# Final norm: reciprocal root kept in PSUM for the Vector engine's output chunks, with a Scalar copy for the Pool engine's chunks

A Trainium2 kernel in raw Bass, reviewed for correctness before it was run.

## The reference

~~~python
import jax, jax.numpy as jnp
from jax import lax
import numpy as np
D_MODEL = 1024
BATCH = 1
SEQ = 512
DEPTH = 1
DEC_BATCH = 1
DEC_SEQ = 64
PAST_LEN = 256
CHUNK = 64
GLA_HEADS = 4
GLA_DK = 64
GLA_DV = 128
GLA_LOWRANK = 16
GLA_TAU = 16.0
GLA_BLOCK = 16
ATT_HEADS = 8
ATT_KV_HEADS = 2
ATT_HD = 64
IDX_HEADS = 4
IDX_DIM = 64
TOPK_MAX = 256
D_FF = 2816
EPS = 1e-6
GLA_QK = GLA_HEADS * GLA_DK
GLA_V = GLA_HEADS * GLA_DV
ATT_Q = ATT_HEADS * ATT_HD
ATT_KV = ATT_KV_HEADS * ATT_HD
MIX_WIDTH = GLA_V + ATT_Q
IN_WIDTH = 2 * GLA_QK + GLA_V + GLA_LOWRANK + GLA_V + ATT_Q + 2 * ATT_KV + IDX_HEADS * IDX_DIM + IDX_DIM + IDX_HEADS
kernel_name = 'hybrid_gla_dsa_macaron_stream_step'
def _split_points():
    sizes = (GLA_QK, GLA_QK, GLA_V, GLA_LOWRANK, GLA_V, ATT_Q, ATT_KV, ATT_KV, IDX_HEADS * IDX_DIM, IDX_DIM, IDX_HEADS)
    pts, acc = [], 0
    for s in sizes[:-1]:
        acc += s
        pts.append(acc)
    return pts
def _alibi_slopes():
    return jnp.asarray([2.0 ** (-8.0 * (h + 1) / ATT_HEADS) for h in range(ATT_HEADS)], jnp.float32)
def _rmsnorm(x, g):
    xf = x.astype(jnp.float32)
    y = xf * lax.rsqrt(jnp.mean(xf * xf, axis=-1, keepdims=True) + EPS)
    return (y * g.astype(jnp.float32)).astype(x.dtype)
def _swiglu(h, w_gate, w_up, w_down):
    return (jax.nn.silu(h @ w_gate) * (h @ w_up)) @ w_down
def _gla_recurrence(q, k, v, log_a, s0):
    B, L, H, _ = q.shape
    DV = v.shape[-1]
    C = GLA_BLOCK
    pad = (-L) % C
    f32 = jnp.float32
    padw = ((0, 0), (0, pad), (0, 0), (0, 0))
    q, k, v, log_a = (jnp.pad(t.astype(f32), padw) for t in (q, k, v, log_a))
    n = (L + pad) // C
    def to_blocks(t):
        return t.reshape(B, n, C, H, t.shape[-1]).transpose(1, 0, 3, 2, 4)
    qb, kb, vb, gb = (to_blocks(t) for t in (q, k, v, log_a))
    bb = jnp.cumsum(gb, axis=3)
    causal = jnp.tril(jnp.ones((C, C), dtype=bool))
    def step(S, blk):
        qc, kc, vc, bc = blk
        tot = bc[:, :, -1:, :]
        q_dec = qc * jnp.exp(bc)
        k_dec = kc * jnp.exp(-bc)
        k_end = kc * jnp.exp(tot - bc)
        A = jnp.where(causal, jnp.einsum('bhtk,bhsk->bhts', q_dec, k_dec), 0.0)
        o = jnp.einsum('bhtk,bhkv->bhtv', q_dec, S) + jnp.einsum('bhts,bhsv->bhtv', A, vc)
        S = S * jnp.exp(tot)[:, :, 0, :, None] + jnp.einsum('bhsk,bhsv->bhkv', k_end, vc)
        return S, o
    sT, ob = lax.scan(step, s0.astype(f32), (qb, kb, vb, bb))
    o = ob.transpose(1, 0, 3, 2, 4).reshape(B, n * C, H, DV)[:, :L]
    return o, sT
def _gla_mixer(gq, gk, gv, ga, gr, w_a2, b_a, g_gla, s0):
    B, L, _ = gq.shape
    q = gq.reshape(B, L, GLA_HEADS, GLA_DK) * (GLA_DK ** -0.5)
    k = gk.reshape(B, L, GLA_HEADS, GLA_DK)
    v = gv.reshape(B, L, GLA_HEADS, GLA_DV)
    log_a = jax.nn.log_sigmoid((ga @ w_a2 + b_a).astype(jnp.float32)) / GLA_TAU
    log_a = log_a.reshape(B, L, GLA_HEADS, GLA_DK)
    o, sT = _gla_recurrence(q, k, v, log_a, s0)
    o = _rmsnorm(o.astype(gv.dtype), g_gla).reshape(B, L, GLA_V)
    return o * jax.nn.silu(gr), sT.astype(s0.dtype)
def _dsa_block(q, iq, iw, q_pos, k_all, v_all, ik_all, topk):
    B, Q = q.shape[:2]
    Lk = k_all.shape[1]
    f32 = jnp.float32
    k_pos = jnp.arange(Lk, dtype=jnp.int32)
    limit = (q_pos // CHUNK + 1) * CHUNK
    logits = jnp.einsum('bqhd,bld->bqhl', iq.astype(f32), ik_all)
    score = jnp.einsum('bqh,bqhl->bql', iw.astype(f32), jax.nn.relu(logits))
    admissible = k_pos[None, :] < limit[:, None]
    score = jnp.where(admissible[None], score, -jnp.inf)
    _, idx = lax.top_k(score, topk)
    sel_pos = k_pos[idx]
    sel_ok = sel_pos < limit[None, :, None]
    gather = jax.vmap(lambda rows, i: rows[i])
    kg = gather(k_all, idx).astype(f32)
    vg = gather(v_all, idx).astype(f32)
    qg = q.astype(f32).reshape(B, Q, ATT_KV_HEADS, ATT_HEADS // ATT_KV_HEADS, ATT_HD)
    s = jnp.einsum('bqgrd,bqkgd->bqgrk', qg, kg) * (ATT_HD ** -0.5)
    dist = jnp.abs(q_pos[None, :, None] - sel_pos).astype(f32)
    slopes = _alibi_slopes().reshape(ATT_KV_HEADS, ATT_HEADS // ATT_KV_HEADS)
    s = s - slopes[None, None, :, :, None] * dist[:, :, None, None, :]
    s = jnp.where(sel_ok[:, :, None, None, :], s, -jnp.inf)
    p = jax.nn.softmax(s, axis=-1)
    o = jnp.einsum('bqgrk,bqkgd->bqgrd', p, vg)
    return o.reshape(B, Q, ATT_Q).astype(q.dtype)
def _layer(x, c, past_k, past_v, past_ik, s0,
           w_ada, b_ada, g_ffn1, w1_gate, w1_up, w1_down, g_mix, w_in, w_a2, b_a, g_gla,
           g_q, g_k, w_out, g_ffn2, w2_gate, w2_up, w2_down, g_out):
    B, L, _ = x.shape
    P = past_k.shape[1]
    mod = jax.nn.silu(c) @ w_ada + b_ada
    sh1, sc1, gt1, sh2, sc2, gt2, sh3, sc3, gt3 = jnp.split(mod[:, None, :], 9, axis=-1)
    h = _rmsnorm(x, g_ffn1) * (1 + sc1) + sh1
    x = x + 0.5 * gt1 * _swiglu(h, w1_gate, w1_up, w1_down)
    h = _rmsnorm(x, g_mix) * (1 + sc2) + sh2
    z = h @ w_in
    gq, gk, gv, ga, gr, aq, ak, av, iq, ik, iw = jnp.split(z, _split_points(), axis=-1)
    gla_out, sT = _gla_mixer(gq, gk, gv, ga, gr, w_a2, b_a, g_gla, s0)
    q = _rmsnorm(aq.reshape(B, L, ATT_HEADS, ATT_HD), g_q)
    k = _rmsnorm(ak.reshape(B, L, ATT_KV_HEADS, ATT_HD), g_k)
    v = av.reshape(B, L, ATT_KV_HEADS, ATT_HD)
    iq = iq.reshape(B, L, IDX_HEADS, IDX_DIM)
    iw = iw * ((IDX_HEADS * IDX_DIM) ** -0.5)
    k_all = jnp.concatenate([past_k.astype(k.dtype), k], axis=1)
    v_all = jnp.concatenate([past_v.astype(v.dtype), v], axis=1)
    ik_all = jnp.concatenate([past_ik.astype(ik.dtype), ik], axis=1).astype(jnp.float32)
    q_pos = P + jnp.arange(L, dtype=jnp.int32)
    topk = min(TOPK_MAX, (P + L) // 4)
    if L <= CHUNK:
        att = _dsa_block(q, iq, iw, q_pos, k_all, v_all, ik_all, topk)
    else:
        n = L // CHUNK
        def to_chunks(t):
            return t.reshape(B, n, CHUNK, *t.shape[2:]).swapaxes(0, 1)
        att = lax.map(lambda a: _dsa_block(a[0], a[1], a[2], a[3], k_all, v_all, ik_all, topk),
                      (to_chunks(q), to_chunks(iq), to_chunks(iw), q_pos.reshape(n, CHUNK)))
        att = att.swapaxes(0, 1).reshape(B, L, ATT_Q)
    x = x + gt2 * (jnp.concatenate([gla_out, att], axis=-1) @ w_out)
    h = _rmsnorm(x, g_ffn2) * (1 + sc3) + sh3
    x = x + 0.5 * gt3 * _swiglu(h, w2_gate, w2_up, w2_down)
    x = _rmsnorm(x, g_out)
    return x, k, v, ik, sT
def setup_inputs(seed: int = 0) -> dict:
    key = jax.random.key(seed)
    ks = iter(jax.random.split(key, 40))
    f32 = jnp.float32
    def nrm(shape, scale):
        return jax.random.normal(next(ks), shape, f32) * scale
    def gain(shape):
        return 1.0 + 0.02 * jax.random.normal(next(ks), shape, f32)
    D = D_MODEL
    return {
        'x_prompt': nrm((BATCH, SEQ, D), 1.0),
        'x_sample': nrm((DEC_BATCH, DEC_SEQ, D), 1.0),
        'c_prompt': nrm((BATCH, D), 1.0),
        'c_sample': nrm((DEC_BATCH, D), 1.0),
        'cache_k': nrm((DEPTH, DEC_BATCH, PAST_LEN, ATT_KV_HEADS, ATT_HD), 1.0),
        'cache_v': nrm((DEPTH, DEC_BATCH, PAST_LEN, ATT_KV_HEADS, ATT_HD), 1.0),
        'cache_idx_k': nrm((DEPTH, DEC_BATCH, PAST_LEN, IDX_DIM), 1.0),
        'state_gla': nrm((DEPTH, DEC_BATCH, GLA_HEADS, GLA_DK, GLA_DV), 0.5),
        'w_ada': nrm((DEPTH, D, 9 * D), 0.5 * D ** -0.5),
        'b_ada': nrm((DEPTH, 9 * D), 0.02),
        'g_ffn1': gain((DEPTH, D)),
        'w1_gate': nrm((DEPTH, D, D_FF), D ** -0.5),
        'w1_up': nrm((DEPTH, D, D_FF), D ** -0.5),
        'w1_down': nrm((DEPTH, D_FF, D), D_FF ** -0.5),
        'g_mix': gain((DEPTH, D)),
        'w_in': nrm((DEPTH, D, IN_WIDTH), D ** -0.5),
        'w_a2': nrm((DEPTH, GLA_LOWRANK, GLA_QK), GLA_LOWRANK ** -0.5),
        'b_a': nrm((DEPTH, GLA_QK), 0.1),
        'g_gla': gain((DEPTH, GLA_DV)),
        'g_q': gain((DEPTH, ATT_HD)),
        'g_k': gain((DEPTH, ATT_HD)),
        'w_out': nrm((DEPTH, MIX_WIDTH, D), MIX_WIDTH ** -0.5),
        'g_ffn2': gain((DEPTH, D)),
        'w2_gate': nrm((DEPTH, D, D_FF), D ** -0.5),
        'w2_up': nrm((DEPTH, D, D_FF), D ** -0.5),
        'w2_down': nrm((DEPTH, D_FF, D), D_FF ** -0.5),
        'g_out': gain((DEPTH, D)),
    }
def reference(x_prompt, x_sample, c_prompt, c_sample, cache_k, cache_v, cache_idx_k, state_gla,
              w_ada, b_ada, g_ffn1, w1_gate, w1_up, w1_down, g_mix, w_in, w_a2, b_a, g_gla,
              g_q, g_k, w_out, g_ffn2, w2_gate, w2_up, w2_down, g_out):
    yp, ys = x_prompt, x_sample
    Bp = x_prompt.shape[0]
    pk_l, pv_l, pik_l, ps_l = [], [], [], []
    sk_l, sv_l, sik_l, ss_l = [], [], [], []
    empty_k = jnp.zeros((Bp, 0, ATT_KV_HEADS, ATT_HD), x_prompt.dtype)
    empty_ik = jnp.zeros((Bp, 0, IDX_DIM), x_prompt.dtype)
    zero_s = jnp.zeros((Bp, GLA_HEADS, GLA_DK, GLA_DV), state_gla.dtype)
    for l in range(DEPTH):
        params = (w_ada[l], b_ada[l], g_ffn1[l], w1_gate[l], w1_up[l], w1_down[l], g_mix[l], w_in[l],
                  w_a2[l], b_a[l], g_gla[l], g_q[l], g_k[l], w_out[l], g_ffn2[l], w2_gate[l], w2_up[l],
                  w2_down[l], g_out[l])
        yp, k1, v1, i1, s1 = _layer(yp, c_prompt, empty_k, empty_k, empty_ik, zero_s, *params)
        ys, k2, v2, i2, s2 = _layer(ys, c_sample, cache_k[l], cache_v[l], cache_idx_k[l], state_gla[l], *params)
        pk_l.append(k1); pv_l.append(v1); pik_l.append(i1); ps_l.append(s1)
        sk_l.append(k2); sv_l.append(v2); sik_l.append(i2); ss_l.append(s2)
    return (yp, ys,
            jnp.stack(pk_l), jnp.stack(pv_l), jnp.stack(pik_l), jnp.stack(ps_l),
            jnp.stack(sk_l), jnp.stack(sv_l), jnp.stack(sik_l), jnp.stack(ss_l))
_drawn_inputs = setup_inputs
def setup_inputs(seed=0):
    import zlib
    import numpy as np
    out = dict(_drawn_inputs(seed))
    spreads = {}
    factors = {'cache_k': 23.844,
     'state_gla': 3.783,
     'g_ffn1': 8.0,
     'g_gla': 179.603,
     'g_q': 200.0,
     'g_k': 25.048,
     'g_ffn2': 22.531,
     'g_out': 21.742,
     'cache_v': 8.0,
     'cache_idx_k': 6.005}
    for name, (base, spread) in spreads.items():
        noise = np.random.default_rng([zlib.crc32(name.encode()), seed]).standard_normal(out[name].shape)
        drawn = base * np.exp(spread * noise) if base else spread * noise
        out[name] = __import__('jax').numpy.asarray(drawn.astype(out[name].dtype))
    for name, factor in factors.items():
        out[name] = (out[name] * factor).astype(out[name].dtype)
    return out
~~~

## The kernel before

This version passed the check below.

Parts that the change does not touch are left out, as marked.

~~~python
from contextlib import ExitStack
import numpy as np
import concourse.bass as bass
from concourse import mybir
ALU = mybir.AluOpType
ACT = mybir.ActivationFunctionType
F32 = mybir.dt.float32
F32R = mybir.dt.float32r
I32 = mybir.dt.int32
P = 128
D = 1024
KD = D // P
DFF = 2816
NF = DFF // P
NPROMPT = 512
NSAMPLE = 64
T = NPROMPT + NSAMPLE
HALF = T // 2
PAST = 256
LSAMPLE = PAST + NSAMPLE
CREDIT = 2
LAG = 4
SPARE = 2
GLA_HEADS, GLA_DK, GLA_DV, LOWRANK, GBLOCK = 4, 64, 128, 16, 16
TAU = 16.0
HEADS, KV_HEADS, HD = 8, 2, 64
PER_KV = HEADS // KV_HEADS
IDX_HEADS = 4
EPS = 1e-6
TOPK_PROMPT = min(256, NPROMPT // 4)
TOPK_SAMPLE = min(256, LSAMPLE // 4)
INADMISSIBLE = -3.0e38
TAKEN = -3.4e38
DROPPED = -1.0e30
IQ, IK, GA, AK, AV, AQ, GR, GQ, GK, GV = 0, 2, 3, 4, 5, 6, 10, 14, 16, 18
NZ = 22
BESIDE = (9 * KD - 2 * KD) // 2
MIXER_LOADS = 16 * 7
DOWN_PARTS = ((0, 6), (6, 5), (11, 6), (17, 5))
TILES = [(P * i, P, P * (i + 1), TOPK_PROMPT // 8) for i in range(4)] + [(NPROMPT, NSAMPLE, LSAMPLE, TOPK_SAMPLE // 8)]
SAMPLE = 4
ATTENTION_ORDER = (0, SAMPLE, 1, 2, 3)
CONST_AT = {}
# ... lines 44 to 46 left out
NCONST = sum(w for _, w in CONST_AT.values())
FAR = 1.0e30
FARTHEST = 3.4e38
def program(nc, I, O):
    with ExitStack() as ctx:
# ... lines 52 to 148 left out
        acc = ctx.enter_context(nc.psum_tensor("acc", [P, 4, 512], F32))
        aux = ctx.enter_context(nc.psum_tensor("aux", [P, 4, 512], F32))
        def sem(name):
            return ctx.enter_context(nc.semaphore(name))
        def accumulator(b):
            return acc[:, 2 * b:2 * b + 2, 0:HALF]
        def wide(b):
            return aux[:, 2 * b:2 * b + 2, 0:HALF]
        def qk_square(j):
# ... lines 158 to 166 left out
        def mix_lo(k):
            return mixed_lo[k][:, :]
        def halves(ap):
            return ap.rearrange("p (a n) -> p a n", a=2)
        small_in, x_in, mixer_in = sem("small_in"), sem("x_in"), sem("mixer_in")
        units_in = [sem(f"units_in{n}") for n in range(KD)]
        cond_in, cond_row_in, row_made, row_kept, last_square = (
            sem(n) for n in ("cond_in", "cond_row_in", "row_made", "row_kept", "last_square"))
        raw_in = [sem(f"raw_in{n}") for n in range(2)]
        ada_in = [sem(f"ada_in{n}") for n in range(2)]
        rounded, split, used = sem("rounded"), sem("split"), sem("used")
        cond_ready, cond_all_ready, start_sum, ada_step, ada_kept = (
            sem(n) for n in ("cond_ready", "cond_all_ready", "start_sum", "ada_step", "ada_kept"))
        mod_ready, shift_ready = sem("mod_ready"), sem("shift_ready")
        shift_column, xs_rounded, xs_ready, late_used, late_out = (
            sem(n) for n in ("shift_column", "xs_rounded", "xs_ready", "late_used", "late_out"))
        consts_ready, sq_ready, sumsq_ready, ss_ready, rms_ready, rstd_ready, scaled, shifted, h_ready = (
            sem(n) for n in ("consts_ready", "sq_ready", "sumsq_ready", "ss_ready", "rms_ready", "rstd_ready",
                             "scaled", "shifted", "h_ready"))
        silu_ready, g_full, g_rounded, g_ready, x_part, x_added, square_made = (
            sem(n) for n in ("silu_ready", "g_full", "g_rounded", "g_ready", "x_part", "x_added", "square_made"))
        z_ready, mix_rounded, mix_ready = sem("z_ready"), sem("mix_rounded"), sem("mix_ready")
        iw_made, iw_ready, logit_made, relu_ready, logit_used = (
            sem(n) for n in ("iw_made", "iw_ready", "logit_made", "relu_ready", "logit_used"))
        top_found, top_taken = sem("top_found"), sem("top_taken")
        za_made, log_ready, decay_ready, exp_ready, gla_in_ready = (
            sem(n) for n in ("za_made", "log_ready", "decay_ready", "exp_ready", "gla_in_ready"))
        qk_sq, qk_ss, qk_rms, qk_rstd, qk_wide, qk_ready, keys_joined = (
            sem(n) for n in ("qk_sq", "qk_ss", "qk_rms", "qk_rstd", "qk_wide", "qk_ready", "keys_joined"))
        v_turned, v_ready = sem("v_turned"), sem("v_ready")
        v_made, v_kept, k_made, tok_ready, block_ready, attn_even, attn_made, attn_ready, u_made, s_ready, inter_made, o_ready, s_first = (
            sem(n) for n in ("v_made", "v_kept", "k_made", "tok_ready", "block_ready", "attn_even", "attn_made", "attn_ready", "u_made",
                             "s_ready", "inter_made", "o_ready", "s_first"))
        o_within, attn_zero, q_zero, q_apart = sem("o_within"), sem("attn_zero"), sem("q_zero"), sem("q_apart")
        gla_sq, gla_ss, gla_rms, gla_rstd, gla_wide, gla_scaled, gla_done = (
            sem(n) for n in ("gla_sq", "gla_ss", "gla_rms", "gla_rstd", "gla_wide", "gla_scaled", "gla_done"))
        s_made, s_biased, p_exp, pT_made, pT_ready, pv_made, att_ready = (
            sem(n) for n in ("s_made", "s_biased", "p_exp", "pT_made", "pT_ready", "pv_made", "att_ready"))
        inverse_ready, inverse_turned, inverse_kept = (
            sem(n) for n in ("inverse_ready", "inverse_turned", "inverse_kept"))
        y_ready, y_gained, y_pool_ready = sem("y_ready"), sem("y_gained"), sem("y_pool_ready")
        Y_POOL, Y_VECTOR = (1, 3, 6), (0, 2, 4, 5, 7)
        stored, y_stored = sem("stored"), sem("y_stored")
        act_step, vec_step = sem("act_step"), sem("vec_step")
        FFN1, DOWN1, Z0, WOUT, FFN2, DOWN2 = np.cumsum([0, 2 * NF, 4 * KD, NZ, KD, 2 * NF]).tolist()
        SLOTS = len(TILES) * HEADS
        STEPS = T // GBLOCK
        PAIRS = SLOTS // 2
        BESIDE_Z = 12
        FIRST_UNIT = 14
        MIX_ORDER = (4, 5, 6, 7, 0, 1, 2, 3)
        def gla_steps(p):
            return list(range(5 * (p - BESIDE_Z), 5 * (p - BESIDE_Z) + 5)) if p < PAIRS else []
        def addition_place(n):
            return acc[:, 1 + n // 2 % 2 * 2, 2 * P * (n % 2):2 * P * (n % 2 + 1)]
        def pair_of(unit, quarter):
            place_in_order = 4 * (unit - FIRST_UNIT) + quarter - 4
            return (place_in_order // 2, place_in_order % 2) if place_in_order >= 0 else (-1, place_in_order % 2)
        def tile_of(p):
            return ATTENTION_ORDER[p // PER_KV]
        def turned_group(p):
            return (p - 5) // PER_KV if p >= 5 and (p - 5) % PER_KV == 0 else None
        def state_slot(n):
            return (n + n // (NPROMPT // GBLOCK)) % 9
        def first_free(n):
            return n - 7 + n // (NPROMPT // GBLOCK)
        block = ctx.enter_context(nc.Block())
        @block.sync
        def _(sp):
# ... lines 236 to 267 left out
            sp.dma_start(mod[:, :, :], I["b_ada"]).then_inc(small_in, 16)
            sp.dma_start(gains[:, :, :], I["gains"]).then_inc(small_in, 16)
            for n in (1, 2):
                load_units(n)
# ... lines 272 to 303 left out
            for k in range(KD):
                if k in Y_POOL:
                    sp.wait_ge(y_pool_ready, Y_POOL.index(k) + 1)
                else:
                    sp.wait_ge(y_ready, Y_VECTOR.index(k) + 1)
                sp.dma_start(O["yT"][:, k, :], y[:, k, :]).then_inc(y_stored, 16)
            sp.wait_ge(y_stored, 16 * KD)
            sp.wait_ge(stored, 16 * 5)
        @block.gpsimd
        def _(pool):
            pool.sem_inc(split, CREDIT)
            pool.memset(ones[:, :], 1.0).then_inc(consts_ready, 1)
            pool.memset(eps, EPS).then_inc(consts_ready, 1)
            def low_half(u, slot, nk=KD):
                pool.wait_ge(rounded, u + 1)
                pool.tensor_tensor(w_lo[:, slot, 0:nk, :], raw[:, slot, 0:nk, :], w_hi[:, slot, 0:nk, :].bitcast(F32),
                                   ALU.subtract).then_inc(split, 1)
            def ahead(first, down_first, next_size):
# ... lines 322 to 324 left out
                for s in range(4):
                    low_half(down_first - 2 + s, s % 2, KD if s < 2 else DOWN_PARTS[s % 2][1])
                with pool.Fori(0, KD // 2 - 1) as i:
                    for q in range(8):
                        low_half(i * 8 + (down_first + 2 + q), q % 2, DOWN_PARTS[q % 2][1])
# ... lines 330 to 333 left out
            def paired(first, count):
                with pool.Fori(0, count // 2) as i:
                    for s in range(2):
                        low_half(i * 2 + (first + s), s)
# ... lines 338 to 340 left out
            paired(Z0 + 2, NZ - 2)
            pool.wait_ge(gla_in_ready, 2)
            pool.wait_ge(split, Z0 + NZ + CREDIT)
            for r in range(2):
                if r:
                    pool.wait_ge(q_zero, 1)
                rows = slice(GLA_DK * (1 - r), GLA_DK * (2 - r))
                pool.memset(q_half[rows, :, r, :], 0.0).then_inc(q_zero, 1)
            pool.wait_ge(q_zero, 2)
            paired(Z0 + NZ, 2)
            pool.wait_ge(z_ready, NZ + SPARE)
            pool.wait_ge(split, WOUT + 2 + CREDIT)
            pool.memset(attn[:, :, :, :], 0.0).then_inc(attn_zero, 1)
            pool.wait_ge(attn_zero, 1)
            pool.wait_ge(mixer_in, MIXER_LOADS)
            for i, (t0, nt, _, _) in enumerate(TILES):
                for half in range(nt // (4 * GBLOCK)):
                    blocks = slice(4 * half, 4 * half + 4)
                    pool.wait_ge(tok_ready, i + 1)
                    if i:
                        pool.wait_ge(u_made, 4 * i - 2 + 2 * half)
                    pool.tensor_tensor(
                        k_block[0:nt, blocks, :],
                        k_tok[0:nt, :].rearrange("p (o n) -> p o n", o=1).to_broadcast([nt, 4, 2 * P]),
                        c("block", nt)[:, blocks].rearrange("p (n o) -> p n o", o=1).to_broadcast([nt, 4, 2 * P]),
                        ALU.mult).then_inc(block_ready, 1)
            paired(WOUT + 2, KD)
            ahead(FFN2, DOWN2, 0)
            pool.wait_ge(rstd_ready, 8)
            for n, k in enumerate(Y_POOL):
                pool.wait_ge(y_gained, n + 1)
                pool.tensor_tensor(y[:, k, :], y[:, k, :], rstd[:, :], ALU.mult).then_inc(y_pool_ready, 1)
        @block.scalar
        def _(act):
            steps = [0]
            for s in (z_ready, silu_ready):
                act.sem_inc(s, SPARE)
            def settle(ins):
                steps[0] += 1
                ins.then_inc(act_step, 1)
                act.wait_ge(act_step, steps[0])
            def round_unit(n, u, slot, nk=KD):
                act.wait_ge(raw_in[slot], n)
                act.wait_ge(used, u + 1)
                act.activation(w_hi[:, slot, 0:nk, :], raw[:, slot, 0:nk, :], ACT.Copy).then_inc(rounded, 1)
            def round_next(u, slot, nk=KD):
                round_unit(16 * (u // 2 + 1), u, slot, nk)
            def rms(n):
                for half in range(2):
                    act.wait_ge(ss_ready, 2 * n + half + 1)
                    act.activation(rstd[:, HALF * half:HALF * (half + 1)], aux[:, half, 0:HALF], ACT.Sqrt, bias=eps,
                                   scale=1.0 / D).then_inc(rms_ready, 1)
            def unnormed(n, d):
                act.wait_ge(mod_ready, n)
                act.wait_ge(x_added, KD * (n - 1) + d + 1 + SPARE)
                for sample, cols in enumerate((slice(0, NPROMPT), slice(NPROMPT, T))):
                    ins = act.activation(h_hi[:, d, cols], x[:, d, cols], ACT.Copy, scale=mod[:, KD * (3 * n + 1) + d, sample:sample + 1])
                ins.then_inc(xs_rounded, 1)
            def last_squares(n):
                act.wait_ge(x_added, KD * n + SPARE)
                act.wait_ge(sumsq_ready, (KD - 1) * (n + 1) - 1 + SPARE)
                for half in range(2):
                    cols = slice(HALF * half, HALF * (half + 1))
                    act.activation(tmp_b[:, 1, cols], x[:, KD - 1, cols], ACT.Square).then_inc(last_square, 1)
            def norm(n, shift_at):
# ... lines 406 to 413 left out
                for k in range(KD):
                    if n == 0 and k % 2 == 0:
                        act.wait_ge(row_made, k // 2 + 1)
                        act.activation(start_row[0:2, k // 2 % 2, :], aux[0:2, 2 + k // 2 % 2, :], ACT.Copy).then_inc(row_kept, 1)
                        if k == 4:
                            for s in range(2):
# ... lines 420 to 432 left out
            def ffn(n, first, down_first, next_size):
                done = NF * (n - 1)
                def silu(f):
                    act.wait_ge(used, f * 2 + (first + 1 + CREDIT))
                    act.wait_ge(g_full, f + (done + SPARE))
                    act.activation(halves(tmp_a[:, 0, :]), accumulator(0), ACT.Silu).then_inc(silu_ready, 1)
                def silu_late():
                    act.wait_ge(late_out, 3)
# ... lines 441 to 444 left out
                def silu_beside():
                    act.wait_ge(used, first + 3 + CREDIT)
                    act.wait_ge(g_full, 1 + (done + SPARE))
                    act.activation(halves(tmp_a[:, 0, :]), wide(0), ACT.Silu).then_inc(silu_ready, 1)
                act.preload_act_table(ACT.Silu)
                if n == 2:
# ... lines 451 to 500 left out
            def kept_beside(j):
                act.wait_ge(used, Z0 + 2 + j + 1 + CREDIT)
                act.activation(halves(z[:, 2 + j, :]), wide(j), ACT.Copy).then_inc(z_ready, 1)
            def index_weights():
                act.wait_ge(iw_made, 1)
# ... lines 506 to 534 left out
            def values_by_token():
                act.wait_ge(v_turned, 1)
                act.activation(v_prompt[:, :, :], aux[:, 0, :].rearrange("p (i n) -> p i n", i=4), ACT.Copy).then_inc(v_ready, 1)
                act.activation(v_sample[0:NSAMPLE, 2, :], aux[0:NSAMPLE, 1, 0:P], ACT.Copy).then_inc(v_ready, 1)
            def qk_root():
                act.wait_ge(qk_ss, 5)
                act.activation(halves(rstd[0:10, :]), aux[0:10, 2:4, 0:HALF], ACT.Sqrt, bias=eps[0:10, :],
                               scale=1.0 / HD).then_inc(qk_rms, 1)
            def queries_apart():
                act.wait_ge(gla_in_ready, 2)
                for r in range(2):
                    rows = slice(GLA_DK * r, GLA_DK * (r + 1))
                    act.activation(q_half[rows, :, r, :], z[rows, GQ:GQ + 2, :], ACT.Copy).then_inc(q_apart, 1)
            def exponential(m):
                g, kv, r = m // HEADS, m % 2, m // 2 % PER_KV
# ... lines 550 to 557 left out
            def turned(m):
# ... lines 559 to 564 left out
                if rest:
                    act.activation(probs_t[0:rest, m % 4, full, 0:nq], src[0:rest, full, 0:nq], ACT.Copy)
                act.activation(probs_t[:, m % 4, 0:full, 0:nq], src[:, 0:full, 0:nq], ACT.Copy).then_inc(pT_ready, 1)
            def inverse_copied(g):
                _, nq, _, _ = TILES[ATTENTION_ORDER[g]]
# ... lines 570 to 572 left out
                act.activation(inverse_t[:, :, 0:nq], aux[:, 3, :].rearrange("p (r q) -> p r q", r=4)[:, :, 0:nq],
                               ACT.Copy).then_inc(inverse_kept, 1)
            def pair_begun(p):
                if turned_group(p) is not None:
# ... lines 577 to 615 left out
            for u in range(4, NZ):
# ... lines 617 to 620 left out
                act.activation(halves(z[:, u, :]), accumulator(u % 2),
                               ACT.Silu if GR <= u < GR + 4 else ACT.Copy).then_inc(z_ready, 1)
                between(u, 3)
            def kept_values(i):
                _, nt, _, _ = TILES[i]
                act.wait_ge(v_made, i + 1)
                if i >= 2:
                    act.wait_ge(inter_made, 8 * (i - 1))
                act.activation(v_tok[0:nt, i % 2, :], acc[0:nt, 0, :], ACT.Copy).then_inc(v_kept, 1)
            def kept_keys(i):
                _, nt, _, _ = TILES[i]
                act.wait_ge(k_made, i + 1)
                if i:
                    act.wait_ge(block_ready, 2 * i)
                act.activation(k_tok[0:nt, :], acc[0:nt, 0, 0:2 * P], ACT.Copy).then_inc(tok_ready, 1)
            def gla_out(i):
                t0, nt, _, _ = TILES[i]
                act.wait_ge(inter_made, min(8 * (i + 1), STEPS))
                act.activation(z[:, GV:GV + 4, t0:t0 + nt], acc[:, 2, :].rearrange("p (h n) -> p h n", h=4)[:, :, 0:nt],
                               ACT.Copy).then_inc(o_ready, 1)
            def gla_step(n):
                i, b = n // 8, n % 8
# ... lines 643 to 652 left out
            def gla_root(t):
                t0, nt, _, _ = TILES[t]
                sums_of = acc[0:4, 0, 0:nt] if t < SAMPLE else aux[0:4, 0, 0:nt]
                act.wait_ge(gla_ss, t + 1)
                act.activation(rstd[0:4, t0:t0 + nt], sums_of, ACT.Sqrt, bias=eps[0:4, :], scale=1.0 / GLA_DV).then_inc(gla_rms, 1)
            kept_values(0)
            for p in range(BESIDE_Z, PAIRS + 2):
# ... lines 660 to 663 left out
                    pair_ended(p)
                    for n in steps_here:
                        gla_step(n)
                else:
                    for q in range(5):
                        if q == 0:
                            pair_begun(p)
                        if q == 2:
                            pair_ended(p)
                        for n in steps_here[q:q + 1]:
                            gla_step(n)
            act.wait_ge(att_ready, len(TILES))
            for k in range(4, KD):
                act.activation(mix_hi(k), z[:, AQ + k - 4, :], ACT.Copy).then_inc(mix_rounded, 1)
            act.wait_ge(gla_done, len(TILES))
            for k in range(GLA_HEADS):
                act.activation(mix_hi(k), z[:, GV + k, :], ACT.Copy).then_inc(mix_rounded, 1)
            for d in range(KD):
                round_next(WOUT + 2 + d, d % 2)
                if d < KD - 1:
                    unnormed(2, d)
            norm(2, 6 * KD)
            ffn(2, FFN2, DOWN2, 0)
            act.preload_act_table(ACT.Sqrt)
            rms(3)
            for k in Y_POOL:
                act.activation(y[:, k, :], x[:, k, :], ACT.Copy, scale=gains[:, 3, k:k + 1]).then_inc(y_gained, 1)
        @block.tensor
        def _(pe):
            pe.sem_inc(used, CREDIT)
            def product(u, slot, b, operand_hi, operand_lo, ks, first=True, last=True):
                pe.wait_ge(split, u + (1 + CREDIT))
                for n, k in enumerate(ks):
                    for m, (w, a) in enumerate(((w_hi, operand_hi), (w_hi, operand_lo), (w_lo, operand_hi))):
                        for half in range(2):
                            ins = pe.matmul(acc[:, 2 * b + half, 0:HALF], w[:, slot, n, :],
                                            a(k)[:, HALF * half:HALF * (half + 1)],
                                            start=first and n == 0 and m == 0, stop=last and n == len(ks) - 1 and m == 2)
                ins.then_inc(used, 1)
            def product_pair(u, arrived, before, hi, lo, place=acc, order=tuple(range(KD))):
                for step in range(KD + LAG):
                    for b, at_k in ((0, step), (1, step - LAG)):
                        if not 0 <= at_k < KD:
                            continue
                        if at_k == 0:
                            pe.wait_ge(split, u + b + 1 + CREDIT)
                        if b == 0:
                            pe.wait_ge(arrived, before + at_k + 1)
                        k = order[at_k]
                        for m, (w, a) in enumerate(((w_hi, hi), (w_hi, lo), (w_lo, hi))):
                            for half in range(2):
                                ins = pe.matmul(place[:, 2 * b + half, 0:HALF], w[:, b, k, :], a(k)[:, HALF * half:HALF * (half + 1)],
                                                start=at_k == 0 and m == 0, stop=at_k == KD - 1 and m == 2)
                        if at_k == KD - 1:
                            ins.then_inc(used, 1)
            def unnormed_pair(n, u):
                for step in range(KD + LAG):
                    for b, k in ((0, step), (1, step - LAG)):
# ... lines 722 to 729 left out
                        for m, (w, a) in enumerate(((w_hi, h_hi), (w_hi, h_lo), (w_lo, h_hi))):
                            for half, cols in enumerate((slice(0, HALF), slice(HALF, T + 2))):
                                ins = pe.matmul(acc[:, 2 * b + half, 0:HALF + 2 * half], w[:, b, k, :], a[:, k, cols],
                                                start=k == 0 and m == 0, stop=k == KD - 1 and m == 2)
                        if k == KD - 1:
# ... lines 735 to 1101 left out
                for j in range(2):
                    pe.wait_ge(x_added, i * 2 + (KD + j - 1 + SPARE))
                    product(i * 2 + (WOUT + j), j, j, mix_hi, mix_lo, range(KD))
            ffn(2, FFN2, DOWN2)
        @block.vector
        def _(vec):
            steps = [0]
            for s in (x_added, g_full, g_ready, ada_step, ada_kept, sumsq_ready):
                vec.sem_inc(s, SPARE)
            def mark(ins):
                steps[0] += 1
                ins.then_inc(vec_step, 1)
                return steps[0]
            def settle(ins):
                vec.wait_ge(vec_step, mark(ins))
            def modulate(n, scale_at):
                wide = gains[:, n, :].rearrange("p (k o) -> p k o", o=1).to_broadcast([P, KD, 2])
                scales = mod[:, scale_at:scale_at + KD, :]
                vec.scalar_tensor_tensor(scales, scales, 1.0, wide, ALU.add, ALU.mult).then_inc(mod_ready, 1)
                vec.wait_ge(mod_ready, n)
            def half_gate(gate_at):
                gates = mod[:, gate_at:gate_at + KD, :]
                settle(vec.tensor_scalar(gates, gates, 0.5, None, ALU.mult))
            def norm_rstd(n):
                for half in range(2):
                    vec.wait_ge(rms_ready, 2 * n + half + 1)
                    part = rstd[:, HALF * half:HALF * (half + 1)]
                    vec.reciprocal(part, part).then_inc(rstd_ready, 1)
            def scaled_tile(n, k):
                vec.wait_ge(rstd_ready, 2 * n + 2)
                if k >= 3:
                    vec.wait_ge(h_ready, KD * n + k - 2)
                for s, cols in enumerate((slice(0, NPROMPT), slice(NPROMPT, T))):
                    ins = vec.scalar_tensor_tensor(scaled_x[k % 3][:, cols], x[:, k, cols], mod[:, KD * (3 * n + 1) + k, s:s + 1],
                                                   rstd[:, cols], ALU.mult, ALU.mult)
                ins.then_inc(scaled, 1)
            def low_tile(n, k, shift_at):
                vec.wait_ge(shifted, KD * n + k + 1)
                for s, cols in enumerate((slice(0, NPROMPT), slice(NPROMPT, T))):
                    ins = vec.scalar_tensor_tensor(h_lo[:, k, cols], scaled_x[k % 3][:, cols],
                                                   mod[:, shift_at + k, s:s + 1], h_hi[:, k, cols].bitcast(F32),
                                                   ALU.add, ALU.subtract)
                ins.then_inc(h_ready, 1)
            def norm(n, shift_at):
                for k in range(KD + 1):
                    if k < KD:
                        scaled_tile(n, k)
                    if k:
                        low_tile(n, k - 1, shift_at)
            def unnormed_low(n, d):
                vec.wait_ge(xs_rounded, KD * (n - 1) + d + 1)
                for sample, cols in enumerate((slice(0, NPROMPT), slice(NPROMPT, T))):
                    ins = vec.scalar_tensor_tensor(h_lo[:, d, cols], x[:, d, cols], mod[:, KD * (3 * n + 1) + d, sample:sample + 1],
                                                   h_hi[:, d, cols].bitcast(F32), ALU.mult, ALU.subtract)
                ins.then_inc(xs_ready, 1)
            def shift_columns(shift_at):
# ... lines 1158 to 1160 left out
            def late(j, made, out):
                vec.wait_ge(used, made)
                vec.tensor_tensor(halves(out), accumulator(j), halves(rstd[:, :]), ALU.mult)
                vec.tensor_copy(from_shift[:, j, :], acc[:, 2 * j + 1, HALF:HALF + 2]).then_inc(late_out, 1)
            def pair(p):
                vec.wait_ge(ada_kept, p + SPARE)
                for j in range(2):
                    vec.wait_ge(ada_in[j], p * 16 + 16)
                    for s in range(2):
                        vec.wait_ge(ada_step, p * 4 + (2 * j + s + SPARE))
                        vec.tensor_tensor_reduce(unused_products, halves(ada[:, j, :]), halves(cond_all[:, s, :]), 1.0, 0.0,
                                                 ALU.mult, ALU.add, ada_part[:, 2 * j + s:2 * j + s + 1]).then_inc(ada_step, 1)
                vec.wait_ge(ada_step, p * 4 + (4 + SPARE))
                units = mod[:, bass.ds(p * 2 + 2 * KD, 2), :].rearrange("p u s -> p (u s)")
                vec.tensor_tensor(units, units, ada_part, ALU.add).then_inc(ada_kept, 1)
            def add_out(d, b, count, made, squared, gate_at, last_chunk=False):
# ... lines 1177 to 1191 left out
                if last_chunk:
                    for half in range(2):
                        xs = x[:, d, HALF * half:HALF * (half + 1)]
                        vec.tensor_tensor(tmp_b[:, b, HALF * half:HALF * (half + 1)], xs, xs, ALU.mult).then_inc(last_square, 1)
                    return
                xs = x[:, bass.ds(d, 1), :].rearrange("p o n -> p (o n)")
                vec.tensor_tensor(tmp_b[:, b, :], xs, xs, ALU.mult).then_inc(square_made, 1)
                vec.wait_ge(square_made, squared - (KD - 1) + 1)
                vec.wait_ge(sumsq_ready, squared + SPARE)
# ... lines 1201 to 1203 left out
            def ffn(n, added):
                down_first = DOWN1 if n == 1 else DOWN2
                done = NF * (n - 1)
                def hidden(f, up=accumulator(1)):
# ... lines 1208 to 1211 left out
                    vec.wait_ge(g_ready, f + done + SPARE)
                    vec.tensor_tensor(halves(tmp_a[:, 1, :]), halves(tmp_a[:, 0, :]), up, ALU.mult).then_inc(g_full, 1)
                    rounded_hidden(f)
                def hidden_late():
# ... lines 1216 to 1349 left out
            for j, n in enumerate(tiles):
                vec.tensor_tensor(qk_square(j), z[:, n, :], z[:, n, :], ALU.mult).then_inc(qk_sq, 1)
            first_rounds(3)
            vec.wait_ge(qk_rms, 1)
# ... lines 1354 to 1356 left out
            for j, n in enumerate(tiles):
                vec.wait_ge(qk_wide, j + 1)
                vec.scalar_tensor_tensor(halves(z[:, n, :]), halves(z[:, n, :]), gain_k if j == 0 else gain_sloped[:, j - 1:j],
                                         wide(j % 2), ALU.mult, ALU.mult).then_inc(qk_ready, 1)
            vec.wait_ge(qk_ready, 5)
            vec.tensor_copy(kT_sample[:, PAST:LSAMPLE], z[:, AK, NPROMPT:T]).then_inc(keys_joined, 1)
            def gla_inputs():
                vec.wait_ge(exp_ready, 4)
                vec.wait_ge(z_ready, GV + SPARE)
                for j in range(2):
                    mark(vec.scalar_tensor_tensor(z[:, GQ + j, :], z[:, GQ + j, :], GLA_DK ** -0.5, exp_q[:, j, :], ALU.mult, ALU.mult))
                    mark(vec.tensor_tensor(k_dec[:, j, :], z[:, GK + j, :], exp_k[:, j, :], ALU.mult))
                    vec.wait_ge(vec_step, steps[0])
                    vec.tensor_tensor(z[:, GK + j, :], z[:, GK + j, :], exp_end[:, j, :], ALU.mult).then_inc(gla_in_ready, 1)
                vec.wait_ge(gla_in_ready, 2)
                mark(vec.memset(state[:, :, 0, :], 0.0))
# ... lines 1373 to 1419 left out
            def tile_squares(i):
                t0, nt, _, _ = TILES[i]
                vec.wait_ge(o_ready, i + 1)
                vec.tensor_tensor(q_half[:, :, :, t0:t0 + nt].rearrange("p j r n -> p (j r) n"), z[:, GV:GV + 4, t0:t0 + nt],
                                  z[:, GV:GV + 4, t0:t0 + nt], ALU.mult).then_inc(gla_sq, 1)
            def gla_inverse(t):
                t0, nt, _, _ = TILES[t]
                vec.wait_ge(gla_rms, t + 1)
                vec.reciprocal(rstd[0:4, t0:t0 + nt], rstd[0:4, t0:t0 + nt]).then_inc(gla_rstd, 1)
            def gla_finish(t):
                t0, nt, _, _ = TILES[t]
# ... lines 1431 to 1433 left out
                vec.scalar_tensor_tensor(o, o, gain_gla, wide_root.rearrange("p (h n) -> p h n", h=4)[:, :, 0:nt],
                                         ALU.mult, ALU.mult).then_inc(gla_scaled, 1)
                vec.wait_ge(gla_scaled, t + 1)
                vec.tensor_tensor(o, o, z[:, GR:GR + 4, t0:t0 + nt], ALU.mult).then_inc(gla_done, 1)
            def far_scores(m):
                ti, kv, r = tile_of(m // 2), m % 2, m // 2 % PER_KV
# ... lines 1440 to 1456 left out
            def attended(g):
# ... lines 1458 to 1460 left out
                vec.tensor_tensor(z[:, AQ:AQ + 4, t0:t0 + nq], aux[:, 2, :].rearrange("p (r q) -> p r q", r=4)[:, :, 0:nq],
                                  inverse_t[:, :, 0:nq], ALU.mult).then_inc(att_ready, 1)
            selection(SAMPLE)
            for p in range(BESIDE_Z):
# ... lines 1465 to 1501 left out
            gla_finish(3)
            attended(4)
            for at_k, k in enumerate(MIX_ORDER):
                source = z[:, GV + k, :] if k < 4 else z[:, AQ + k - 4, :]
                if at_k == 4:
                    gla_finish(SAMPLE)
                vec.wait_ge(mix_rounded, at_k + 1)
                if at_k >= 4:
                    vec.wait_ge(mix_ready, 4)
                vec.tensor_tensor(mix_lo(k), source, mix_hi(k).bitcast(F32), ALU.subtract).then_inc(mix_ready, 1)
            modulate(2, 7 * KD)
            shift_columns(6 * KD)
            zero_sumsq()
            def mixed_chunk(i, j, last=False):
                add_out(i * 2 + j, j, i * 2 + (KD + j), i * 2 + (WOUT + j + 1 + CREDIT), i * 2 + (2 * (KD - 1) + j),
                        5 * KD, last)
            for i in range(KD // 2):
                for j in range(2):
                    mixed_chunk(i, j, i == KD // 2 - 1 and j == 1)
                    unnormed_low(2, 2 * i + j)
            norm_rstd(2)
            norm(2, 6 * KD)
            vec.wait_ge(stored, 16 * 5)
            ffn(2, 2 * KD)
            norm_rstd(3)
            vec.wait_ge(rstd_ready, 8)
            for k in Y_VECTOR:
                vec.scalar_tensor_tensor(y[:, k, :], x[:, k, :], gains[:, 3, k:k + 1], rstd[:, :], ALU.mult, ALU.mult).then_inc(y_ready, 1)
def constants():
    p = np.arange(P)
    out = np.zeros((P, NCONST), np.float32)
    def put(name, value, rows=P):
        a, w = CONST_AT[name]
        out[0:rows, a:a + w] = np.asarray(value, np.float32).reshape(rows, w)
    put("ident", np.eye(P))
    put("causal", (p[:, None] // GBLOCK == p[None, :] // GBLOCK) & (p[:, None] <= p[None, :]))
    put("block", p[:, None] // GBLOCK == np.arange(8)[None, :])
    put("carry", np.tile(np.arange(T) % GBLOCK != 0, (P, 1)))
    put("dist", np.abs(np.arange(512)[None, :] - 384 - p[:, None]))
    row = np.arange(10)
    tile = np.arange(5)
    belongs = row[None, None, :] == 2 * tile[None, :, None] + p[:, None, None] // HD
    put("qk_sum", belongs)
    put("qk_spread", belongs.transpose(2, 1, 0), 10)
    head = np.arange(4)
    own = np.broadcast_to(head[None, :, None] == head[None, None, :], (P, 4, 4))
    put("gla_sum", own)
    put("gla_spread", own.transpose(2, 1, 0), 4)
    slot_head = PER_KV * (p[:, None] // HD) + np.arange(PER_KV)[None, :]
    put("slope", -(2.0 ** (slot_head + 1)) * HD ** -0.5)
    return out
INPUTS = {
    "x": (P, KD, T), "cond": (P, KD, 2), "cond_row": (1, 2 * D), "b_ada": (P, 9 * KD, 2), "gains": (P, 4, KD), "small": (P, 6), "const": (P, NCONST),
    "w_ada_units": (KD // 2, P, KD, 4 * P), "w_ada_rows": (7 * KD, P, D), "w_in": (NZ, P, D), "w_a2": (LOWRANK, 2 * P),
    "w_out": (KD, P, D), "w1_gate": (NF, P, D), "w1_up": (NF, P, D), "w1_down": (KD, P, DFF),
# ... lines 1557 to 1559 left out
OUTPUTS = {"yT": (P, KD, T), "kT": (P, T), "vT": (P, T), "ikT": (HD, T), "state_prompt": (P, 2, GLA_DV),
           "state_sample": (P, 2, GLA_DV)}
def laid_out(v):
# ... lines 1563 to 1577 left out
    out["small"] = np.stack([np.tile(v["g_q"][0], 2), np.tile(v["g_k"][0], 2), v["g_gla"][0],
# ... lines 1579 to 1600 left out
def kernel(**inputs):
# ... lines 1602 to 1604 left out
    given = {n: nc.dram_tensor(f"{n}_in", shape, F32, kind="ExternalInput").ap() for n, shape in INPUTS.items()}
    made = {n: nc.dram_tensor(f"{n}_out", shape, F32, kind="ExternalOutput").ap() for n, shape in OUTPUTS.items()}
# ... lines 1607 to 1617 left out
~~~

## The change

The last RMS norm splits its eight output chunks between Vector (five) and Pool (three), and both used to read `rstd` from SBUF. Vector now writes the reciprocal to PSUM banks `aux[:, 2:4, 0:HALF]` and reads it there as `wide(1)`, so each of its output instructions has only one full SBUF input stream and stays off the read interface shared with Pool. Scalar, once it has scaled Pool's chunks by the gain, copies the two halves back to `rstd` in SBUF, because Pool cannot read PSUM. A new semaphore, `rstd_kept`, tells Pool when the copy is complete.

~~~diff
--- before.py
+++ after.py
@@ -203,9 +203,9 @@
         s_made, s_biased, p_exp, pT_made, pT_ready, pv_made, att_ready = (
             sem(n) for n in ("s_made", "s_biased", "p_exp", "pT_made", "pT_ready", "pv_made", "att_ready"))
         inverse_ready, inverse_turned, inverse_kept = (
             sem(n) for n in ("inverse_ready", "inverse_turned", "inverse_kept"))
-        y_ready, y_gained, y_pool_ready = sem("y_ready"), sem("y_gained"), sem("y_pool_ready")
+        y_ready, y_gained, y_pool_ready, rstd_kept = sem("y_ready"), sem("y_gained"), sem("y_pool_ready"), sem("rstd_kept")
         Y_POOL, Y_VECTOR = (1, 3, 6), (0, 2, 4, 5, 7)
         stored, y_stored = sem("stored"), sem("y_stored")
         act_step, vec_step = sem("act_step"), sem("vec_step")
         FFN1, DOWN1, Z0, WOUT, FFN2, DOWN2 = np.cumsum([0, 2 * NF, 4 * KD, NZ, KD, 2 * NF]).tolist()
@@ -365,9 +365,9 @@
                         c("block", nt)[:, blocks].rearrange("p (n o) -> p n o", o=1).to_broadcast([nt, 4, 2 * P]),
                         ALU.mult).then_inc(block_ready, 1)
             paired(WOUT + 2, KD)
             ahead(FFN2, DOWN2, 0)
-            pool.wait_ge(rstd_ready, 8)
+            pool.wait_ge(rstd_kept, 2)
             for n, k in enumerate(Y_POOL):
                 pool.wait_ge(y_gained, n + 1)
                 pool.tensor_tensor(y[:, k, :], y[:, k, :], rstd[:, :], ALU.mult).then_inc(y_pool_ready, 1)
         @block.scalar
@@ -687,8 +687,11 @@
             act.preload_act_table(ACT.Sqrt)
             rms(3)
             for k in Y_POOL:
                 act.activation(y[:, k, :], x[:, k, :], ACT.Copy, scale=gains[:, 3, k:k + 1]).then_inc(y_gained, 1)
+            for half in range(2):
+                act.wait_ge(rstd_ready, 6 + half + 1)
+                act.activation(rstd[:, HALF * half:HALF * (half + 1)], aux[:, 2 + half, 0:HALF], ACT.Copy).then_inc(rstd_kept, 1)
         @block.tensor
         def _(pe):
             pe.sem_inc(used, CREDIT)
             def product(u, slot, b, operand_hi, operand_lo, ks, first=True, last=True):
@@ -1125,9 +1128,9 @@
             def norm_rstd(n):
                 for half in range(2):
                     vec.wait_ge(rms_ready, 2 * n + half + 1)
                     part = rstd[:, HALF * half:HALF * (half + 1)]
-                    vec.reciprocal(part, part).then_inc(rstd_ready, 1)
+                    vec.reciprocal(part if n < 3 else aux[:, 2 + half, 0:HALF], part).then_inc(rstd_ready, 1)
             def scaled_tile(n, k):
                 vec.wait_ge(rstd_ready, 2 * n + 2)
                 if k >= 3:
                     vec.wait_ge(h_ready, KD * n + k - 2)
@@ -1525,9 +1528,10 @@
             ffn(2, 2 * KD)
             norm_rstd(3)
             vec.wait_ge(rstd_ready, 8)
             for k in Y_VECTOR:
-                vec.scalar_tensor_tensor(y[:, k, :], x[:, k, :], gains[:, 3, k:k + 1], rstd[:, :], ALU.mult, ALU.mult).then_inc(y_ready, 1)
+                vec.scalar_tensor_tensor(halves(y[:, k, :]), halves(x[:, k, :]), gains[:, 3, k:k + 1], wide(1),
+                                         ALU.mult, ALU.mult).then_inc(y_ready, 1)
 def constants():
     p = np.arange(P)
     out = np.zeros((P, NCONST), np.float32)
     def put(name, value, rows=P):
~~~

## The check

The check is the build for the chip, then a run in the instruction-level simulator with its race detector on. The run must end, and the outputs must be finite and agree with the reference within bounds. The ways it can end:

A. it passes
B. a data race: two accesses to the same memory (SBUF, PSUM or DRAM) that nothing orders, a PSUM bank conflict among them
C. a semaphore race: a wait that different increments can meet, or an increment or clear that is not ordered with a wait and can change what the wait sees
D. deadlock or hang: instructions wait on each other for ever, whether the build finds the cycle, the simulator stops, or the run times out
E. NaN or inf turns up in an output or on the way
F. wrong values: finite, but they differ from the reference by more than the check allows
G. a read of memory that was never written or still holds another tile's data, or an access out of bounds
H. the build refuses the kernel: no space, an operand or instruction that the hardware rules do not allow, or a check of the builder such as low-precision accumulation
I. the chip stops the program with an error

## The review, before the run

**Counts.** `norm_rstd(n)` adds two to `rstd_ready` for each of four norms, so the last two increments make 7 and 8. Scalar waits `6 + half + 1`, which is 7 then 8. Vector still waits for 8 before its output loop. `rstd_kept` gets exactly two increments and Pool waits for 2. One more semaphore makes about 117 by name, below the 256 on the core, of which some are reserved.

**Deadlock.** Scalar runs `rms(3)`, then three gain copies, then waits on `rstd_ready`. Vector needs only `rms_ready` to raise it. Pool needs `rstd_kept` and `y_gained`, both from Scalar. There is no cycle.

**`rstd` in SBUF.** Scalar writes the root and Vector's reciprocal reads it. Scalar overwrites each half only after that half's `rstd_ready` increment, so write-after-read is ordered. Pool reads after both copies. Vector no longer reads `rstd` in this phase. Safe.

**PSUM write and read-back on Vector.** The reciprocals write banks 2 and 3 of `aux`. `vec.wait_ge(rstd_ready, 8)` stands before the first `wide(1)` read. Closed.

**Earlier users of banks 2 and 3.** The sums of squares that `rms(3)` reads are in `aux[:, half, 0:HALF]`, banks 0 and 1. Earlier visible uses of banks 2 and 3 (query/key norm, attention) lie behind long semaphore chains. Any use early in `ffn(2)` would be ordered ahead of the last down products. No leftover PE write is apparent.

**Shapes and operands.** `halves(y[:, k, :])`, `halves(x[:, k, :])` and `wide(1)` are all `[128, 2, 288]`. The output instruction has one PSUM tensor input, as the query/key norm code already does. Writes are fp32. Pool touches no PSUM. `wide` in `modulate` is local to that function and does not hide the outer one.

**Numerics.** The reciprocal is the same fp32 value and the products are the same. Every byte read has been written.

**Scalar against Vector on banks 2 and 3.** This place deserves the least trust. After `rstd_ready` reaches 8, two engines read the same banks. Scalar runs `act.activation(rstd[...], aux[:, 2 + half, 0:HALF], ACT.Copy)`. Vector runs five `scalar_tensor_tensor` instructions with `wide(1)`, which spans both banks on all 128 partitions. Vector never waits for `rstd_kept`, and Scalar never waits for `y_ready`, so nothing orders the two streams.

The Trainium skill's "PSUM — Partial Sum Buffer" page says any two different engines on one bank and quadrant at once collide. It names a Scalar read against a Vector read as measured, with an error status and mostly wrong data.

The overlap is not a corner case. Take zero as the start of Scalar's first root:

- Scalar's two roots take about 0.5 µs each, ending near 1.0 µs.
- Its three 576-element gain copies take about 0.75 µs each, ending near 3.3 µs.
- Its two PSUM copies then run from about 3.3 to 4.2 µs.
- Vector's reciprocals end near 1.5 µs. Its five output instructions, about 0.75 µs each, run to about 5.3 µs.

Scalar's copies therefore fall in the middle of Vector's output loop. Each Vector instruction crosses both banks.

The half-0 copy is guarded only by value 7. It cannot touch the bank that the half-1 reciprocal writes, so that pair is clean. The open pair is copy against output loop.

The remaining doubt is whether the detector counts two reads of one bank as a conflict. By a plain read/write rule they are harmless, and then the version passes. By the chip's bank rule they are unordered accesses. The visible earlier code tends to give simultaneous Scalar and Vector work separate banks: `accumulator(0)` for the SiLU and `accumulator(1)` for the up product, `aux` bank 3 for the inverse copy and bank 2 for the attended values. It therefore does not show that shared reads are accepted.

A: 0.34, B: 0.58, C: 0.01, D: 0.01, E: 0.01, F: 0.01, G: 0.01, H: 0.02, I: 0.01

Forecast: B

## The result

The version failed with a data race.

~~~text
PsumBankConflict: PSUM bank conflict (core 0): DVE READ(aux) and the earlier Activation READ(aux) both use PSUM bank 6, partitions 0-31, and nothing orders them: the earlier instruction is Activation instruction #515 and engine DVE is only synchronized with Activation instructions through #511. Two engines may not access one 2048-byte PSUM bank within the same 32-partition quadrant at the same time, reads included and whether or not their bytes overlap (here partitions 0-127 on Activation and 0-127 on DVE): the bank is one single-ported RAM per partition and the hardware does not arbitrate. On trn2 the NEFF runs to completion and NRT reports TRAINIUM_NC_ERROR_TYPE_PSUM_COLLISION (NRT_EXEC_COMPLETED_WITH_ERR, code 1004), a colliding read can return corrupted data and a colliding Activation or DVE write is mostly dropped; measured for every pairing of a PE write, an Activation read or write and a DVE read or write in one block, clean across quadrants and across banks. Order the two with a semaphore wait, or put them on different banks. (neuron-cc's scheduler fences such pairs, in a pass concourse does not run; Tile serializes the accesses to each PSUM bank.)
Prior Instruction I-1885 : ACT Activation wait:S[rstd_ready]>=7 out=[dt.float32@rstd_55_set:[[576, 128], [1, 288]]] in=[dt.float32@aux_set+1024:[[2048, 128], [1, 288]], 0, 1, 0] func=ActivationFunctionType.Copy  update:S[rstd_kept]++1
Current Instruction I-8093 : DVE TensorScalarPtr wait:S[rstd_ready]>=8 out=[dt.float32@y_111_set:[[4608, 128], [1, 576]]] in=[dt.float32@x_49_set:[[4608, 128], [1, 576]], dt.float32@gains_51_set+24:[[32, 128], [1, 1]], dt.float32@aux_set+1024:[[2048, 128], [512, 2], [1, 288]]] op0=AluOpType.mult reverse0=False op1=AluOpType.mult reverse1=False apply_transpose=False is_tensor_scalar_addr=False is_scalar_tensor_tensor=True is_tensor_tensor_scan=False negate_second_output=False  update:S[y_ready]++1
~~~

## The repair

A later version passed the same check. Against the failing version:

~~~diff
--- before.py
+++ after.py
@@ -360,19 +360,19 @@
                     if i:
                         pool.wait_ge(u_made, 4 * i - 2 + 2 * half)
                     pool.tensor_tensor(
                         k_block[0:nt, blocks, :],
                         k_tok[0:nt, :].rearrange("p (o n) -> p o n", o=1).to_broadcast([nt, 4, 2 * P]),
                         c("block", nt)[:, blocks].rearrange("p (n o) -> p n o", o=1).to_broadcast([nt, 4, 2 * P]),
                         ALU.mult).then_inc(block_ready, 1)
             paired(WOUT + 2, KD)
             ahead(FFN2, DOWN2, 0)
-            pool.wait_ge(rstd_kept, 2)
+            pool.wait_ge(rstd_ready, 8)
             for n, k in enumerate(Y_POOL):
                 pool.wait_ge(y_gained, n + 1)
                 pool.tensor_tensor(y[:, k, :], y[:, k, :], rstd[:, :], ALU.mult).then_inc(y_pool_ready, 1)
         @block.scalar
         def _(act):
             steps = [0]
             for s in (z_ready, silu_ready):
                 act.sem_inc(s, SPARE)
             def settle(ins):
@@ -684,19 +684,19 @@
                     unnormed(2, d)
             norm(2, 6 * KD)
             ffn(2, FFN2, DOWN2, 0)
             act.preload_act_table(ACT.Sqrt)
             rms(3)
             for k in Y_POOL:
                 act.activation(y[:, k, :], x[:, k, :], ACT.Copy, scale=gains[:, 3, k:k + 1]).then_inc(y_gained, 1)
             for half in range(2):
                 act.wait_ge(rstd_ready, 6 + half + 1)
-                act.activation(rstd[:, HALF * half:HALF * (half + 1)], aux[:, 2 + half, 0:HALF], ACT.Copy).then_inc(rstd_kept, 1)
+                act.activation(aux[:, 2 + half, 0:HALF], rstd[:, HALF * half:HALF * (half + 1)], ACT.Copy).then_inc(rstd_kept, 1)
         @block.tensor
         def _(pe):
             pe.sem_inc(used, CREDIT)
             def product(u, slot, b, operand_hi, operand_lo, ks, first=True, last=True):
                 pe.wait_ge(split, u + (1 + CREDIT))
                 for n, k in enumerate(ks):
                     for m, (w, a) in enumerate(((w_hi, operand_hi), (w_hi, operand_lo), (w_lo, operand_hi))):
                         for half in range(2):
                             ins = pe.matmul(acc[:, 2 * b + half, 0:HALF], w[:, slot, n, :],
@@ -1123,19 +1123,19 @@
                 vec.scalar_tensor_tensor(scales, scales, 1.0, wide, ALU.add, ALU.mult).then_inc(mod_ready, 1)
                 vec.wait_ge(mod_ready, n)
             def half_gate(gate_at):
                 gates = mod[:, gate_at:gate_at + KD, :]
                 settle(vec.tensor_scalar(gates, gates, 0.5, None, ALU.mult))
             def norm_rstd(n):
                 for half in range(2):
                     vec.wait_ge(rms_ready, 2 * n + half + 1)
                     part = rstd[:, HALF * half:HALF * (half + 1)]
-                    vec.reciprocal(part if n < 3 else aux[:, 2 + half, 0:HALF], part).then_inc(rstd_ready, 1)
+                    vec.reciprocal(part, part).then_inc(rstd_ready, 1)
             def scaled_tile(n, k):
                 vec.wait_ge(rstd_ready, 2 * n + 2)
                 if k >= 3:
                     vec.wait_ge(h_ready, KD * n + k - 2)
                 for s, cols in enumerate((slice(0, NPROMPT), slice(NPROMPT, T))):
                     ins = vec.scalar_tensor_tensor(scaled_x[k % 3][:, cols], x[:, k, cols], mod[:, KD * (3 * n + 1) + k, s:s + 1],
                                                    rstd[:, cols], ALU.mult, ALU.mult)
                 ins.then_inc(scaled, 1)
             def low_tile(n, k, shift_at):
@@ -1521,19 +1521,19 @@
             for i in range(KD // 2):
                 for j in range(2):
                     mixed_chunk(i, j, i == KD // 2 - 1 and j == 1)
                     unnormed_low(2, 2 * i + j)
             norm_rstd(2)
             norm(2, 6 * KD)
             vec.wait_ge(stored, 16 * 5)
             ffn(2, 2 * KD)
             norm_rstd(3)
-            vec.wait_ge(rstd_ready, 8)
+            vec.wait_ge(rstd_kept, 2)
             for k in Y_VECTOR:
                 vec.scalar_tensor_tensor(halves(y[:, k, :]), halves(x[:, k, :]), gains[:, 3, k:k + 1], wide(1),
                                          ALU.mult, ALU.mult).then_inc(y_ready, 1)
 def constants():
     p = np.arange(P)
     out = np.zeros((P, NCONST), np.float32)
     def put(name, value, rows=P):
         a, w = CONST_AT[name]
         out[0:rows, a:a + w] = np.asarray(value, np.float32).reshape(rows, w)
~~~

## Which parts matter

Each of these was run through the same check:

- only the part of the repair at lines 369 to 369 (from `pool.wait_ge(rstd_kept, 2)`) of the failing version: failed with a data race, as before
- only the part of the repair at lines 693 to 693 (from `act.activation(rstd[:, HALF * half:HALF * (half + 1)], aux[:, 2 + half`) of the failing version: failed with a data race ("PsumBankConflict: PSUM bank conflict (core 0): DVE READ(aux) and the earlier Activation WRITE(aux) both use PSUM bank 6, partitions 0-31, and nothing orders them: the earlier instruction is Activation instruction #515 and engine DVE is only synchronized with Activation instructions through #511. Two engines may not access one 2048-byte PSUM bank within the same 32-partition quadrant at the same time, reads included and whether or not their bytes overlap (here partitions 0-127 on Activation and 0-127 on DVE): the bank is one single-ported RAM per partitio")
- only the part of the repair at lines 1132 to 1132 (from `vec.reciprocal(part if n < 3 else aux[:, 2 + half, 0:HALF], part).then`) of the failing version: failed with a data race, as before
- only the part of the repair at lines 1530 to 1530 (from `vec.wait_ge(rstd_ready, 8)`) of the failing version: passed the check

## Why

**The fault.** In the failing version two engines read the same two PSUM banks in the last phase, and nothing orders them. Vector's reciprocal writes `aux[:, 2 + half, 0:HALF]` for norm 3 and raises `rstd_ready` to 7 and 8. Two readers start from that one signal:

- Scalar runs `act.activation(rstd[:, HALF * half:HALF * (half + 1)], aux[:, 2 + half, 0:HALF], ACT.Copy)` after `act.wait_ge(rstd_ready, 6 + half + 1)`.
- Vector runs five `scalar_tensor_tensor` instructions that read `wide(1)` after `vec.wait_ge(rstd_ready, 8)`.

`rstd_kept`, which Scalar raises after each copy, is awaited only by Pool. Scalar waits for nothing from Vector's output loop.

**How the message comes about.** `acc` has four banks and `aux` the next four, so `aux[:, 2, ...]` is bank 6, at element 2 × 512 = 1024 of `aux`. Both printed operands start at `aux_set+1024`.

The prior instruction waits for `rstd_ready` ≥ 7, so it is the half-0 copy. The current one reads `gains_51_set+24`, and 24 = 3 × 8 + 0, so it is the `k = 0` chunk, the first trip over `Y_VECTOR`. It spans banks 6 and 7 on all partitions.

The numbers fit the code. The last thing Vector knows of Scalar is `rms_ready`, raised by the second Sqrt of `rms(3)`. If that is #511, the three gain copies for `Y_POOL` are #512 to #514, and the half-0 copy is #515. The message gives exactly this: #515 against a known #511.

The data dependence is sound. Both readers wait for the reciprocal, and both only read. The conflict is over the bank, not over bytes.

**The repair.** The run of line 1530 alone decides: changing `vec.wait_ge(rstd_ready, 8)` to `vec.wait_ge(rstd_kept, 2)` passed. Both copies must then complete before Vector's first read of `wide(1)`, and Scalar does not touch `aux` afterwards. The new wait also covers Vector's read-back of its own reciprocals, because the second copy itself waits for `rstd_ready` to reach 8. This is a real ordering by completion, not a silenced check.

The other three lines do not remove the race:

- Line 369 alone and line 1132 alone failed as before.
- Line 693 alone turned Scalar's read of the bank into a write (by the code, of the root that is still in `rstd`, over the reciprocal): the message became DVE READ against Activation WRITE on bank 6.

Together they reverse the direction of the copy. The reciprocal stays in `rstd` in SBUF, Pool waits for `rstd_ready` to reach 8 and for its gain copies, and Scalar copies it into `aux` for Vector. In that design the wait on `rstd_kept` is also a data dependence, since Vector reads what Scalar writes. The gain is that Pool no longer waits for Scalar's two copies. Those three lines together without line 1530 were not run.

**Not settled.** No run shows what the extra wait costs Vector, which now idles until Scalar has finished three gain copies and two PSUM copies. The tool stops at bank 6; by the code the half-1 copy leaves bank 7 open in the same way, but no message shows it.

## On a chip

Yes, whenever the two reads overlap in time: the Trainium skill's page "PSUM — Partial Sum Buffer" measured a Scalar read against a Vector read on one bank and quadrant as a raised `PSUM_COLLISION` with mostly wrong data, and the tool message names the same error and says that a colliding read can return corrupted data. That they overlap here rests on estimated instruction times; it was not run on a chip.

## The review in hindsight

The review forecast the right letter and named the exact pair. The deciding step was to set the two streams side by side and look for a wait in each direction: "Vector never waits for `rstd_kept`, and Scalar never waits for `y_ready`, so nothing orders the two streams." The tool's #515 against #511 is the first half of that statement in numbers. The review also separated the safe pair, half-0 copy against half-1 reciprocal, from the open one.

One flaw is that it kept 0.34 on a pass because "By a plain read/write rule they are harmless". It had just cited the page on which this very pairing, read against read, is measured as a collision. The list of outcomes also names a PSUM bank conflict under B. The examples of earlier code that it went on to weigh keep Scalar and Vector work on separate banks, and the review rightly said that they do not show shared reads to be accepted.

## What to carry to other kernels

When a value moves from SBUF to PSUM and more than one engine consumes it, check the readers against each other and not only against the writer. A signal from the producer orders each reader after the write but leaves the readers unordered, and Scalar and Vector may not read one bank and quadrant at the same time. List every engine that touches the bank between two semaphore waits, and make one wait for the other's completion or give each its own bank.
